# A change to a kernel

A Trainium2 kernel in raw Bass for eight cores. Each change is traced through the code before it is run; then its result is given, and at the end why.

## The inputs

From the reference program:

~~~python
D_MODEL = 1024
BATCH = 16
SEQ = 2048
DEPTH = 1
RET_HEADS = 4
RET_DK = 128
RET_DV = 256
RET_CHUNK = 128
NSA_HEADS = 8
NSA_KV_GROUPS = 2
NSA_GROUP_HEADS = NSA_HEADS // NSA_KV_GROUPS
NSA_DK = 64
CMP_BLOCK = 32
CMP_STRIDE = 16
CMP_HIDDEN = 256
SEL_BLOCK = 64
SEL_TOPK = 8
WINDOW = 512
D_FF = 2816
CONV_W = 3
EPS = 1e-6
NEG = -1e30
FORCE = 1e9
IN_SIZES = (RET_HEADS * RET_DK, RET_HEADS * RET_DK, RET_HEADS * RET_DV, RET_HEADS * RET_DV,
            NSA_HEADS * NSA_DK,
            NSA_KV_GROUPS * NSA_DK, NSA_KV_GROUPS * NSA_DK, NSA_KV_GROUPS * NSA_DK,
            NSA_KV_GROUPS * NSA_DK, NSA_KV_GROUPS * NSA_DK, NSA_KV_GROUPS * NSA_DK,
            3 * NSA_HEADS, D_MODEL, D_MODEL)
N_IN = sum(IN_SIZES)
def setup_inputs(seed: int = 0) -> dict:
    key = jax.random.key(seed)
    ks = jax.random.split(key, 24)
    f32 = jnp.float32
    def nrm(k, shape, fan_in):
        return jax.random.normal(k, shape, f32) * (fan_in ** -0.5)
    def gain(k, shape):
        return 1.0 + 0.01 * jax.random.normal(k, shape, f32)
    L = DEPTH
    return {
        "x": jax.random.normal(ks[0], (BATCH, SEQ, D_MODEL), f32),
        "norm_mix": gain(ks[1], (L, D_MODEL)),
        "w_in": nrm(ks[2], (L, D_MODEL, N_IN), D_MODEL),
        "ret_gn_g": gain(ks[3], (L, RET_HEADS * RET_DV)),
        "cmp_pos_k": 0.02 * jax.random.normal(ks[4], (L, CMP_BLOCK, NSA_DK), f32),
        "cmp_w1_k": nrm(ks[5], (L, CMP_BLOCK * NSA_DK, CMP_HIDDEN), CMP_BLOCK * NSA_DK),
        "cmp_b1_k": 0.01 * jax.random.normal(ks[6], (L, CMP_HIDDEN), f32),
        "cmp_w2_k": nrm(ks[7], (L, CMP_HIDDEN, NSA_DK), CMP_HIDDEN),
        "cmp_pos_v": 0.02 * jax.random.normal(ks[8], (L, CMP_BLOCK, NSA_DK), f32),
        "cmp_w1_v": nrm(ks[9], (L, CMP_BLOCK * NSA_DK, CMP_HIDDEN), CMP_BLOCK * NSA_DK),
        "cmp_b1_v": 0.01 * jax.random.normal(ks[10], (L, CMP_HIDDEN), f32),
        "cmp_w2_v": nrm(ks[11], (L, CMP_HIDDEN, NSA_DK), CMP_HIDDEN),
        "w_ret_o": nrm(ks[12], (L, RET_HEADS * RET_DV, D_MODEL), RET_HEADS * RET_DV),
        "w_nsa_o": nrm(ks[13], (L, NSA_HEADS * NSA_DK, D_MODEL), NSA_HEADS * NSA_DK),
        "w_out": nrm(ks[14], (L, D_MODEL, D_MODEL), D_MODEL),
        "norm_ffn": gain(ks[15], (L, D_MODEL)),
        "w_up": nrm(ks[16], (L, D_MODEL, 2 * D_FF), D_MODEL),
        "conv_w": nrm(ks[17], (L, CONV_W, D_FF), CONV_W),
        "conv_b": 0.01 * jax.random.normal(ks[18], (L, D_FF), f32),
        "w_down": nrm(ks[19], (L, D_FF, D_MODEL), D_FF),
        "norm_final": gain(ks[20], (D_MODEL,)),
    }
~~~

## The kernel

This version passes the check below. Parts that the changes do not touch are left out, as marked.

~~~python
import contextlib
import numpy as np
import ml_dtypes
import concourse.bass as bass
import concourse.mybir as mybir
from concourse.bass_utils import run_bass_kernel_spmd
F32 = mybir.dt.float32
BF16 = mybir.dt.bfloat16
ALU = mybir.AluOpType
AF = mybir.ActivationFunctionType
AXX = mybir.AxisListType.X
S_LEN = 2048
D = 1024
DFF = 2816
NFC = DFF // 128
EPS = 1e-6
N_IN = 6424
O_RQ, O_RK, O_RV, O_RG, O_NQ, O_KCR, O_VCR, O_KS, O_VS, O_KW, O_VW, O_NG, O_GA, O_GB = (
    0, 512, 1024, 2048, 3072, 3584, 3712, 3840, 3968, 4096, 4224, 4352, 4376, 5400)
TT = 256
NSEQ = 2
NTOK = NSEQ * S_LEN
NTL = NTOK // TT
TPS = S_LEN // TT
class Lane:
    def __init__(self, eng, own=None):
        self.e = eng
        self.seen = {}
        self.own = own
        self.n = 0
    def wait_ge(self, sem, value):
        if value > self.seen.get(sem.name, 0):
            self.seen[sem.name] = value
            self.e.wait_ge(sem, value)
    def settle(self, ins):
        self.n += 1
        ins.then_inc(self.own, 1)
        self.e.wait_ge(self.own, self.n)
def ordinals(order, *kinds):
    out = {}
    for lab in order:
        if lab[0] in kinds:
            out[lab] = len(out) + 1
    return out
def running(order, kinds, of):
    out = [0]
    for lab in order:
        if lab[0] in kinds:
            out.append(out[-1] + of.get(lab[0], 0))
    return out
# ... lines 51 to 98 left out
class Prog:
    def __init__(self):
        self.nc = bass.Bass("TRN2", target_bir_lowering=False)
        self.in_names = []
        self.uid = 0
    def din(self, name, shape, dt=F32):
        self.in_names.append(name)
        return self.nc.dram_tensor(name, list(shape), dt, kind="ExternalInput").ap()
    def sb(self, name, shape, dt):
        self.uid += 1
        return self.st.enter_context(self.nc.sbuf_tensor(f"s{self.uid}_{name}", list(shape), dt))
    def sem(self, name):
        return self.sst.enter_context(self.nc.semaphore(name))
    def build(self):
# ... lines 113 to 131 left out
        self.cd = {}
# ... lines 133 to 135 left out
        self.out = nc.dram_tensor("out", [NTOK, D], F32, kind="ExternalOutput").ap()
        self.x1_scr = nc.dram_tensor("x1_scr", [NTOK, D], F32, kind="Internal").ap()
        self.ma_scr = nc.dram_tensor("ma_scr", [128, 8 * NTOK], BF16, kind="Internal").ap()
        self.mav = self.ma_scr.rearrange("p (c n) -> p c n", c=8)
        self.hT_scr = nc.dram_tensor("hT_scr", [128, 8, NTOK], BF16, kind="Internal").ap()
        self.wup_scr = nc.dram_tensor("wup_scr", [NFC, 128, 2048], BF16, kind="Internal").ap()
        self.wdn_scr = nc.dram_tensor("wdn_scr", [DFF, D], BF16, kind="Internal").ap()
        self.k_scr = nc.dram_tensor("k_scr", [128, 4, NTOK], BF16, kind="Internal").ap()
        self.w1_scr = nc.dram_tensor("w1_scr", [2, 128, 4096], BF16, kind="Internal").ap()
        self.wnq_scr = nc.dram_tensor("wnq_scr", [128, 4096], BF16, kind="Internal").ap()
        self.wno_scr = nc.dram_tensor("wno_scr", [128, 4096], BF16, kind="Internal").ap()
        self.wgb_scr = nc.dram_tensor("wgb_scr", [128, 8192], BF16, kind="Internal").ap()
        self.wout_scr = nc.dram_tensor("wout_scr", [128, 8192], BF16, kind="Internal").ap()
        self.vs_scr = nc.dram_tensor("vs_scr", [128, NTOK // 128, 130], BF16, kind="Internal").ap()
        self.vw_scr = nc.dram_tensor("vw_scr", [128, NTOK // 128, 130], BF16, kind="Internal").ap()
        with contextlib.ExitStack() as st, contextlib.ExitStack() as sst:
            self.st, self.sst = st, sst
            self.banks = [st.enter_context(nc.psum_tensor(f"psf{i}", [128, 512], F32)) for i in range(7)]
# ... lines 154 to 171 left out
            with contextlib.ExitStack() as st2, nc.psum_tensor("psbA", [128, 1024], BF16) as self.psb:
# ... lines 173 to 175 left out
            with contextlib.ExitStack() as outer:
# ... lines 177 to 181 left out
                with contextlib.ExitStack() as st2, nc.psum_tensor("bank7", [128, 512], F32) as self.bank7:
                    self.st = st2
                    self.pass_b()
                with contextlib.ExitStack() as st2, nc.psum_tensor("psbF", [128, 1024], BF16) as self.psb:
# ... lines 186 to 189 left out
    def alloc_x(self, n):
        self.junk = self.sb("junk", [128, D], BF16)
        self.xt = [self.sb(f"xt{i}", [128, D], F32) for i in range(4)]
        self.xn = [self.sb(f"xn{i}", [128, D], BF16) for i in range(n)]
    def load(self, lane, n, dst, src):
        lane.wait_ge(self.s_load[n % 8], 16 * (n // 8))
        lane.e.dma_start(out=dst, in_=src).then_inc(self.s_load[n % 8], 16)
    def landed(self, lane, upto):
        for j in range(8):
            lane.wait_ge(self.s_load[j], 16 * ((upto - j + 7) // 8))
    def load_cr(self, eng, s, k):
        for g in range(2):
            src = self.k_scr.rearrange("p k n -> k p n")[k, g * 64:(g + 1) * 64, :]
            src = src[:, s * S_LEN:(s + 1) * S_LEN]
            eng.dma_start(out=self.CR[k][0:64, g, :], in_=src).then_inc(self.s_cr[s][k], 16)
            eng.dma_start(out=self.CR[k][64:128, g, :].rearrange("p (t x) -> p t x", t=TPS)[:, :, 0:240],
                          in_=src.rearrange("p (t x) -> p t x", t=TPS)[:, :, 16:256]).then_inc(self.s_cr[s][k], 16)
    def hidden(self, eng, bank, k, nch, pairs):
        cr = self.CR[k].rearrange("p g (t q c) -> p g t q c", t=TPS, q=16)
        dst = bank[:, 0:256].rearrange("p (g t c) -> p g t c", g=2, t=TPS)
        for p in pairs:
            w = self.w1s[k][:, p, nch * 128:(nch + 1) * 128]
            q = 2 * (p % 8)
            if p < 8:
                ins = eng.matmul(dst, lhsT=w, rhs=cr[:, :, :, q, :], start=(p == 0), stop=False, skip_group_check=True)
            else:
                eng.matmul(dst[:, :, :, 0:15], lhsT=w, rhs=cr[:, :, :, q, 1:16], start=False, stop=(p == 15), skip_group_check=True)
                ins = eng.matmul(dst[:, :, 0:TPS - 1, 15], lhsT=w, rhs=cr[:, :, 1:TPS, q, 0], start=False, stop=(p == 15), skip_group_check=True)
        return ins
    def pass_a(self):
# ... lines 220 to 248 left out
        R = self.sb("R", [128, 4, 256], F32)
# ... lines 250 to 254 left out
        SG = self.SG
# ... lines 256 to 259 left out
        hidT = [self.sb(f"hidT{k}", [128, 2, 2, 127], BF16) for k in range(2)]
        def project(t):
            out = [("tr", t, 0), ("tr", t, 1)]
            out += [("q", t, 0), ("k", t, 0), ("q", t, 1), ("k", t, 1)]
            out += [("v", t, 0, 0), ("v", t, 0, 1), ("zt", t, 0), ("g", t, 0, 0), ("g", t, 0, 1)]
            out += [("v", t, 1, 0), ("v", t, 1, 1), ("zt", t, 1), ("g", t, 1, 0), ("g", t, 1, 1)]
            return out
        order = [("sq", k // 2, k % 2) for k in range(4)]
        halves = [project(t) for t in range(2)]
        for t in range(2):
            order += [("xn", t, 0), ("xn", t, 1)] + halves[t][0:6]
        for half in halves:
            order += half[6:9] + half[11:14]
        for half in halves:
            order += half[9:11] + half[14:16]
        for t in range(NTL):
            fill = []
            if 1 <= t < NTL - 1:
                fill += [("sq", t + 1, 0), ("sq", t + 1, 1)]
            fill += [("key", t, 0), ("key", t, 1), ("val", t, 0)]
            if 1 <= t < NTL - 1:
                fill += [("xn", t + 1, 0), ("xn", t + 1, 1)]
            ya = [("ya", t - 1, cc) for cc in range(4)] if t >= 1 else []
            if t >= 1:
                fill += [("rot", t - 1, 1)]
            fill += [("val", t, 1)] + ya[0:1]
            new = project(t + 1) if 1 <= t < NTL - 1 else []
            fill += new[0:1] + ya[1:3] + new[1:2] + ya[3:4] + [("ga", t, 0)] + new[2:]
            fill += [("ga", t, 1), ("rot", t, 0), ("ga", t, 2), ("ga", t, 3)]
            core = []
            for c in range(2):
                core += [("inner", t, c), ("mix", t, c), ("kv", t, c, 0), ("kv", t, c, 1), ("norm", t, c)]
            n = 0
            for i, lab in enumerate(core):
                order.append(lab)
                upto = ((i + 1) * len(fill) + len(core) - 1) // len(core)
                order += fill[n:upto]
                n = max(n, upto)
        t = NTL - 1
        order += [("pos", t, k, nch) for k in range(2) for nch in range(2)]
        for s in range(NSEQ):
            order += [("hid", t, s, k, nch) for k in range(2) for nch in range(2)] + [("cmp", t, s, k) for k in range(2)]
            if s == 0:
                order += [("rot", t, 1)] + [("ya", t, cc) for cc in range(4)]
        GEN = ("q", "k", "v", "g", "ga", "key", "val", "ya", "pos", "hid", "cmp")
        gi = ordinals(order, *GEN)
        gen_act = running(order, GEN, {"q": 1, "k": 1, "v": 1, "g": 1, "ga": 1, "key": 1, "val": 1, "hid": 1, "cmp": 1})
        gen_dve = running(order, GEN, {"q": 1, "g": 1, "ya": 1, "pos": 1})
        ti = ordinals(order, "tr", "rot", "zt")
        tr_act = running(order, ("tr", "rot", "zt"), {"tr": 1})
        tr_dve = running(order, ("tr", "rot", "zt"), {"rot": 1, "zt": 1})
        ki = ordinals(order, "kv")
        s_act, s_dve, s_pool = self.sem("r_act"), self.sem("r_dve"), self.sem("r_pool")
# ... lines 313 to 324 left out
        def pe_body(eng):
            pe = Lane(eng)
            def gen_bank(lab):
                i = gi[lab]
                if i > 3:
                    pe.wait_ge(s_ga, gen_act[i - 3])
                    pe.wait_ge(s_gd, gen_dve[i - 3])
                return gen[(i - 1) % 3]
            def tr_bank(lab):
                pe.wait_ge(s_ta, tr_act[ti[lab] - 1])
                pe.wait_ge(s_td, tr_dve[ti[lab] - 1])
            def h_ready(t):
                pe.wait_ge(s_ta, tr_act[ti[("tr", t, 1)]])
            pe.wait_ge(s_const, 32)
            for lab in order:
# ... lines 340 to 376 left out
                elif kind in ("ga", "ya"):
# ... lines 378 to 382 left out
                    else:
                        self.landed(pe, 12)
                        pe.wait_ge(s_td, tr_dve[ti[("rot", t, 1)]])
                        w, rhs = wro, roT
                    for dc in range(2):
# ... lines 388 to 473 left out
        def act_body(eng):
            act = Lane(eng, s_act)
            for lab in order:
# ... lines 477 to 486 left out
                elif kind == "tr":
                    sub = lab[2]
                    act.wait_ge(s_tr, ti[lab])
                    if t >= 2:
                        act.wait_ge(s_gen, gi[("ga", t - 2, 3)])
                        act.wait_ge(s_h[b], 16 * (t // 2))
                    eng.copy(out=hTs[b][:, :, sub * 128:(sub + 1) * 128], in_=psb[:].rearrange("p (k j) -> p k j", k=8)).then_inc(s_ta, 1)
# ... lines 494 to 510 left out
                elif kind == "ga":
                    cc = lab[2]
                    if t >= 1:
                        act.wait_ge(s_gd, gen_dve[gi[("ya", t - 1, cc)]])
                    eng.activation(out=sga[:, 2 * cc:2 * cc + 2, :], in_=bank[:, :].rearrange("p (a n) -> p a n", a=2), func=AF.Sigmoid).then_inc(s_ga, 1)
                elif kind == "key":
# ... lines 517 to 556 left out
        def dve_body(eng):
# ... lines 558 to 565 left out
            for lab in order:
# ... lines 567 to 594 left out
                elif kind == "g":
# ... lines 596 to 598 left out
                    if t >= 2:
                        dve.wait_ge(s_tr, ti[("rot", t - 2, 1)])
                    eng.tensor_tensor(out=sgs[b][:, c, half * 512:(half + 1) * 512], in0=sig[m % 2][:], in1=bank[:, :], op=ALU.mult).then_inc(s_gd, 1)
                elif kind == "inner":
# ... lines 603 to 642 left out
                elif kind == "rot":
                    c = lab[2]
                    dve.wait_ge(s_tr, ti[lab])
                    if t >= 1:
                        dve.wait_ge(s_gen, gi[("ya", t - 1, 3)])
                    eng.tensor_tensor(out=roT[:, :, c * 128:(c + 1) * 128], in0=psb[:].rearrange("p (k j) -> p k j", k=8),
                                      in1=gng[:].unsqueeze(2).to_broadcast([128, 8, 128]), op=ALU.mult).then_inc(s_td, 1)
                elif kind == "ya":
                    cc = lab[2]
                    dve.wait_ge(s_gen, gi[lab])
                    dve.wait_ge(s_ga, gen_act[gi[("ga", t, cc)]])
                    dve.wait_ge(s_st, 16 * t)
                    eng.tensor_tensor(out=maT[:, 2 * cc:2 * cc + 2, :], in0=sga[:, 2 * cc:2 * cc + 2, :], in1=bank[:, :].rearrange("p (a n) -> p a n", a=2), op=ALU.mult).then_inc(s_gd, 1)
        def pool_body(eng):
            pool = Lane(eng, s_pool)
            pool.settle(eng.memset(mhalf[:], -0.5))
            wi = self.w_in.rearrange("(k p) n -> p k n", p=128)
            wo = self.w_ret_o.rearrange("(k p) n -> p k n", p=128)
            wu = self.w_up.rearrange("(k p) (h f c) -> k h p f c", p=128, h=2, c=128)
            us = self.wup_scr.rearrange("f p (h k c) -> k h p f c", h=2, k=8)
            for i in range(6):
                self.load(pool, i, wr[:, :, i * 512:(i + 1) * 512], wi[:, :, i * 512:(i + 1) * 512])
            for lab in order:
                kind, t = lab[0], lab[1]
                if kind == "sq":
                    k = 2 * t + lab[2]
                    pool.wait_ge(s_sq, k + 1)
                    pool.settle(eng.tensor_scalar(out=ss[k % 4][:], in0=ss[k % 4][:], scalar1=EPS, scalar2=None, op0=ALU.add))
                    eng.tensor_tensor(out=ss[k % 4][:], in0=ss[k % 4][:], in1=mhalf[:, 0:1], op=ALU.pow).then_inc(s_rs, 1)
                    if k == 3:
                        for i, (c0, c1) in enumerate(((0, 512), (512, 792))):
                            self.load(pool, 6 + i, wkv[:, :, c0:c1], wi[:, :, O_KCR + c0:O_KCR + c1])
                        for i in range(2):
                            self.load(pool, 8 + i, wga[:, :, i * 512:(i + 1) * 512], wi[:, :, O_GA + i * 512:O_GA + (i + 1) * 512])
                        for i in range(2):
                            self.load(pool, 10 + i, wro[:, :, i * 512:(i + 1) * 512], wo[:, :, i * 512:(i + 1) * 512])
                    if 2 <= t < 10:
                        kc, h = t - 2, lab[2]
                        self.load(pool, 12 + 3 * kc + h, us[kc, h], wu[kc, h])
                        if h == 1:
                            rows = slice(kc * 352, (kc + 1) * 352)
                            self.load(pool, 14 + 3 * kc, self.wdn_scr[rows, :], self.w_down[rows, :])
                    if (t, lab[2]) == (10, 0):
                        for k in range(2):
                            for nch in range(2):
                                self.load(pool, self.w_c + 2 * k + nch, w2[k][:, nch, :], self.w2[k][nch * 128:(nch + 1) * 128, :])
                    elif (t, lab[2]) == (10, 1):
                        for k in range(2):
                            self.load(pool, self.w_c + 4 + k, self.w1_scr[k].rearrange("q (p n) -> q p n", p=16), self.w1[k].rearrange("(p q) n -> q p n", q=128))
                    elif t == 11:
                        g = lab[2]
                        for r in range(4):
                            col = O_NQ + (g * 4 + r) * 64
                            self.load(pool, self.w_c + 6 + 4 * g + r, self.wnq_scr.rearrange("p (k r g d) -> p k r g d", k=8, r=4, g=2)[:, :, r, g, :], wi[:, :, col:col + 64])
                    elif (t, lab[2]) == (12, 0):
                        self.load(pool, self.w_c + 14, self.wno_scr.rearrange("p (k n) -> p k n", k=4), self.w_nsa_o.rearrange("(k p) n -> p k n", p=128))
                    elif (t, lab[2]) == (12, 1):
                        self.load(pool, self.w_c + 15, self.wgb_scr.rearrange("p (k n) -> p k n", k=8), wi[:, :, O_GB:O_GB + D])
                    elif (t, lab[2]) == (13, 0):
                        self.load(pool, self.w_c + 16, self.wout_scr.rearrange("p (k n) -> p k n", k=8), self.w_out.rearrange("(k p) n -> p k n", p=128))
                elif kind == "kv" and lab[3] == 0:
                    n = 2 * t + lab[2]
                    pool.wait_ge(s_var, n + 1)
                    pool.settle(eng.tensor_scalar(out=mv[:, :, 2], in0=mv[:, :, 1], scalar1=EPS, scalar2=None, op0=ALU.add))
                    eng.tensor_tensor(out=mv[:, :, 2], in0=mv[:, :, 2], in1=mhalf[:, 0:4], op=ALU.pow).then_inc(s_std, 1)
            self.landed(pool, self.n_load)
        def sp_body(eng):
            sp = Lane(eng)
            for k in range(4):
                eng.dma_start(out=xt[k][:], in_=self.x[k * 128:(k + 1) * 128, :]).then_inc(s_x[k], 16)
                if k == 1:
                    for dst, src in ((gmix, self.g_mix_row), (ident, self.ident_d)):
                        eng.dma_start(out=dst[:], in_=src).then_inc(s_const, 16)
            for dst, src in ((xi, self.cd["c_xi"]), (zeta, self.cd["c_zeta"]), (dmt, self.cd["c_dmt"]), (gng, self.gng)):
                eng.dma_start(out=dst[:], in_=src).then_inc(s_con2, 16)
            for k in range(2):
                eng.dma_start(out=b1[k][:], in_=self.b1[k]).then_inc(s_c2, 16)
                eng.dma_start(out=posf[k][:], in_=self.posT[k]).then_inc(s_c2, 16)
            sp.wait_ge(s_one, 1)
            for s in range(NSEQ):
                for g in range(2):
                    eng.dma_start(out=self.KCM[s][g][(96, 32)[g]:(100, 36)[g], 0:127], in_=self.cd["c_caug"]).then_inc(self.s_kc, 16)
                    eng.dma_start(out=self.VCO[s][g][0:127, 64:97], in_=self.cd["c_ovl"]).then_inc(self.s_kc, 16)
            for lab in order:
                kind, t = lab[0], lab[1]
                b = t % 2
                ts = slice(t * TT, (t + 1) * TT)
                if lab == ("inner", NTL - 1, 0):
                    sp.wait_ge(s_gen, gi[("g", NTL - 1, 1, 1)])
                    self.landed(sp, self.n_load)
                    for b2 in range(2):
                        sp.wait_ge(s_kv[b2], 48 * 4)
                    for k in range(2):
                        eng.dma_start(out=self.w1s[k].rearrange("p q n -> p (q n)"), in_=self.w1_scr[k]).then_inc(self.s_w1, 16)
                        self.load_cr(eng, 0, k)
                    eng.dma_start(out=self.AR[:, 0:4096], in_=self.wnq_scr).then_inc(self.s_wn, 16)
                    eng.dma_start(out=self.AR[:, 4096:8192], in_=self.wno_scr).then_inc(self.s_wn, 16)
                elif lab in (("hid", NTL - 1, 0, 1, 0), ("rot", NTL - 1, 1)):
                    k = 0 if kind == "hid" else 1
                    sp.wait_ge(s_gen, gi[("hid", NTL - 1, 0, k, 1)])
                    for b2 in range(2):
                        sp.wait_ge(s_kv[b2], 48 * (NTL // 2))
                    self.load_cr(eng, 1, k)
                if kind == "sq" and t >= 2:
                    k = 2 * t + lab[2]
                    sp.wait_ge(s_xn, k - 3)
                    eng.dma_start(out=xt[k % 4][:], in_=self.x[k * 128:(k + 1) * 128, :]).then_inc(s_x[k % 4], 16)
                elif kind == "tr" and lab[2] == 1:
                    sp.wait_ge(s_ta, tr_act[ti[lab]])
                    eng.dma_start(out=self.hT_scr[:, :, ts], in_=hTs[b][:]).then_inc(s_h[b], 16)
                elif kind == "val" and lab[2] == 1:
                    sp.wait_ge(s_ga, gen_act[gi[lab]])
                    eng.dma_start(out=self.k_scr[:, :, ts], in_=kst[b][:]).then_inc(s_kv[b], 16)
                    eng.dma_start(out=self.vs_scr[:, 2 * t:2 * t + 2, :], in_=vst[b][:, 0, :, :, :].rearrange("p s g d -> p s (g d)")).then_inc(s_kv[b], 16)
                    eng.dma_start(out=self.vw_scr[:, 2 * t:2 * t + 2, :], in_=vst[b][:, 1, :, :, :].rearrange("p s g d -> p s (g d)")).then_inc(s_kv[b], 16)
                elif kind == "ya" and lab[2] == 3:
                    sp.wait_ge(s_gd, gen_dve[gi[lab]])
                    eng.dma_start(out=self.mav[:, :, ts], in_=maT[:]).then_inc(s_st, 16)
            sp.wait_ge(s_st, 16 * NTL)
            for b in range(2):
                sp.wait_ge(s_h[b], 16 * (NTL // 2))
                sp.wait_ge(s_kv[b], 48 * (NTL // 2))
        with nc.Block() as block:
            block.tensor(pe_body)
            block.scalar(act_body)
            block.vector(dve_body)
            block.gpsimd(pool_body)
            block.sync(sp_body)
    def at(self, n, sub):
        s, i = ((1, 15 - n), (0, n))[sub]
        return s, i, 16 * s + i
    def qev(self, n, rr):
        return ("qea" if rr == 0 else "qev", n, rr)
    def b_order(self):
        LA, RING = 3, 7
        SLACK = 0.3
        LAT = 0.2
        order, fin, free = [], {}, {"SP": 0.0, "PE": 0.0, "ACT": 0.0, "DVE": 0.0, "POOL": 0.0}
        waiting = []
        starts, ends = [], {}
        def settle_others(now):
            while True:
                best = None
                for w in waiting:
                    if all(f in fin for f in w[3]):
                        at = max([free[w[1]]] + [fin[f] for f in w[3]])
                        ready = max([0.0] + [fin[f] for f in w[3]])
                        if ready <= now and (best is None or ready < best[0]):
                            best = (ready, at, w)
                if best is None:
# ... lines 793 to 798 left out
        def ready_at(item):
            lab, us, follow, group, others = item
            f = list(follow)
            if group is not None and group not in ends:
                if len(starts) >= 3:
                    f.append(ends[starts[-3]])
            if any(x not in fin for x in f):
                return None
            return max([0.0] + [fin[x] for x in f])
        def take(item):
            lab, us, follow, group, others = item
            at = max(free["PE"], ready_at(item))
            settle_others(at)
            if group is not None and group not in ends:
                starts.append(group)
                ends[group] = group[1]
            order.append(lab)
            free["PE"] = at + us
            fin[lab] = at + us + LAT
            waiting.extend(others)
        def run(main, begin, end):
            kinds = [[list(main)], [list(s) for s in begin], [list(s) for s in end]]
            total = [max(1e-9, sum(i[1] for s in k for i in s)) for k in kinds]
            did = [0.0, 0.0, 0.0]
            while any(s for k in kinds for s in k):
                now = free["PE"]
                settle_others(now)
                heads = [(w, s) for w, k in enumerate(kinds) for s in k if s]
                ok = [(w, s, ready_at(s[0])) for w, s in heads]
                ok = [(w, s, r) for w, s, r in ok if r is not None]
                if not ok:
                    nxt = [max([0.0] + [fin[f] for f in w[3]]) for w in waiting if all(f in fin for f in w[3])]
                    free["PE"] = max(now, min(nxt)) + 1e-6
                    continue
                soon = [x for x in ok if x[2] + (SLACK if x[0] else 0.0) <= now]
                if soon:
                    pick = min(soon, key=lambda x: did[x[0]] / total[x[0]])
                else:
                    nxt = [max([0.0] + [fin[f] for f in w[3]]) for w in waiting if all(f in fin for f in w[3])]
                    nxt = [x for x in nxt if x > now]
                    pick = min(ok, key=lambda x: x[2])
                    if nxt and min(nxt) < pick[2]:
                        free["PE"] = min(nxt) + 1e-6
                        continue
                w, s, _ = pick
                did[w] += s[0][1]
                take(s.pop(0))
        def pairs_of(n):
            out = []
            for p in self.pairs[n]:
# ... lines 849 to 852 left out
                acc = p[:4]
                masked = j == i or (sel == 0 and i >= 4 and j == i - 4)
                prev = [("X",) + self.plist[m - 3]] if m >= 3 else []
                ring = [("C",) + self.plist[m - RING]] if m >= RING else []
# ... lines 857 to 888 left out
        def group(name, pieces, us, follow, engine, ev, ev_us, more=()):
            out = []
            for i in range(pieces):
                lab = name + (i,)
                last = i == pieces - 1
                others = [(ev, engine, ev_us, [lab])] + list(more) if last else []
                out.append((lab, us, follow if i == 0 else [], (name, ev), others))
            return out
# ... lines 897 to 951 left out
    def pass_b(self):
# ... lines 953 to 956 left out
        KD = (100, 128)
        QROW = (slice(0, 64), slice(64, 128))
        SROW = (slice(64, 96), slice(0, 32))
        AROW = (slice(96, 100), slice(32, 36))
        KST = [[self.KV0[:, g * S_LEN:(g + 1) * S_LEN] for g in range(2)], [self.sb(f"KST1{g}", [128, S_LEN], BF16) for g in range(2)]]
        KWT = [[self.KV0[:, (2 + g) * S_LEN:(3 + g) * S_LEN] for g in range(2)], [self.sb(f"KWT1{g}", [128, S_LEN], BF16) for g in range(2)]]
# ... lines 963 to 968 left out
        cmask = self.sb("cmask", [128, 2048], BF16)
        caus = self.sb("caus", [128, 128], BF16)
        far = self.sb("far", [128, 128], BF16)
        impB = self.sb("impB", [128, 512], BF16)
# ... lines 973 to 977 left out
        SELB = [self.sb(f"SELB{i}", [128, 96], BF16) for i in range(2)]
# ... lines 979 to 1007 left out
        GEN = {"q": 2, "gb": 2, "wo": 2, "no": 1, "otr": 1, "c_score": 1, "c_pi": 1, "c_po": 1, "c_selT": 1}
        gs, ge = {}, {}
        for lab in order:
# ... lines 1011 to 1016 left out
        reader = {"c_score": "c_exp", "c_pi": "c_imp", "c_po": "c_o", "c_selT": "c_sel", "gb": "gbev", "no": "noev", "wo": "woev", "otr": "otrev"}
        ga = ordinals(order, "c_exp", "qea", "gbev")
        gd = ordinals(order, "qev", "c_imp", "c_o", "c_sel", "noev", "woev", "otrev")
        cmi = ordinals(order, "c_mask")
        cti = ordinals(order, "c_top")
        noi = ordinals(order, "noev")
        mgi = ordinals(order, "merge")
        nsi = ordinals(order, "nso")
        gbi = ordinals(order, "gbev")
        at_noi = {v: k for k, v in noi.items()}
        last_pair = {n: max(pi[("A",) + p] for p in self.pairs[n]) for n in range(NTL)}
        s_act, s_dve = self.sem("a_act"), self.sem("a_dve")
        s_c, s_zero = self.sem("a_c"), self.sem("a_zero")
        s_h = [self.sem(f"a_h{i}") for i in range(3)]
        s_x = [self.sem(f"a_x{i}") for i in range(2)]
        s_m, s_wb = self.sem("a_m"), self.sem("a_wb")
        s_ks = [self.sem(f"a_ks{i}") for i in range(NSEQ)]
        s_qa = [self.sem(f"a_qa{i}") for i in range(2)]
        s_gen, s_ga, s_gd = self.sem("a_gen"), self.sem("a_ga"), self.sem("a_gd")
        s_cm, s_ct = self.sem("a_cm"), self.sem("a_ct")
        s_sc, s_exp, s_mask, s_pv = self.sem("a_sc"), self.sem("a_exp"), self.sem("a_mask"), self.sem("a_pv")
        s_fin, s_add, s_nso, s_mer = self.sem("a_fin"), self.sem("a_add"), self.sem("a_nso"), self.sem("a_mer")
        s_o = [self.sem(f"a_o{i}") for i in range(2)]
        def pe_body(eng):
            pe = Lane(eng)
            def gen_bank(g):
                i = gs[g]
                if i > 3:
                    was = g_list[i - 4]
                    ev = self.qev(*was[1:]) if was[0] == "q" else (reader[was[0]],) + was[1:]
                    if ev in ga:
                        pe.wait_ge(s_ga, ga[ev])
                    else:
                        pe.wait_ge(s_gd, gd[ev])
                return gen[(i - 1) % 3]
            def q_ready(n):
                pe.wait_ge(s_qa[n % 2], 64 * (n // 2 + 1))
                for rr in range(2):
                    ev = self.qev(n, rr)
                    if ev in ga:
                        pe.wait_ge(s_ga, ga[ev])
                    else:
                        pe.wait_ge(s_gd, gd[ev])
            pe.wait_ge(s_zero, 1)
            for lab in order:
                kind, n = lab[0], lab[1]
# ... lines 1063 to 1090 left out
                elif kind in ("c_pi", "c_po"):
                    sub = lab[2]
                    s, i, _ = self.at(n, sub)
                    nb = min(127, 8 * i + 8)
                    c0, c1 = (64, 97) if kind == "c_pi" else (0, 64)
                    bank = gen_bank(g_id)
# ... lines 1097 to 1102 left out
                    ins.then_inc(s_gen, 1)
                elif kind == "c_selT":
                    sub = lab[2]
                    bank = gen_bank(g_id)
                    pe.wait_ge(s_ct, cti[("c_top", n, sub)])
                    eng.matmul(bank[0:96, 0:128], lhsT=SELB[sub][:, :], rhs=ident[:, :], start=True, stop=True).then_inc(s_gen, 1)
                elif kind == "A":
                    _, _, sub, g, sel, j = lab
                    s = self.at(n, sub)[0]
                    p = pi[lab]
                    KT = (KST if sel else KWT)[s][g]
                    q_ready(n)
                    pe.wait_ge(s_ks[s], 16 * 12)
                    pe.wait_ge(s_gd, gd[("c_sel", n, sub)])
                    pe.wait_ge(s_exp, p - 3)
                    eng.matmul(scb[(p - 1) % 3][:, :].rearrange("p (r t) -> p r t", r=4), lhsT=KT[0:KD[g], j * 128:(j + 1) * 128],
                               rhs=QTs[b][g][0:KD[g], :, sub * 128:(sub + 1) * 128], start=True, stop=True).then_inc(s_sc, 1)
                elif kind == "C":
                    _, _, sub, g, sel, j = lab
                    s, i, _ = self.at(n, sub)
                    p = xi[("X",) + lab[1:]]
                    first, last = self.first[lab[1:5]] == lab[1:], self.last[lab[1:5]] == lab[1:]
                    d = di[("D",) + lab[1:5]]
                    V1 = (VS1 if sel else VW1)[s]
                    if first:
# ... lines 1128 to 1131 left out
                    for r in range(4):
                        ins = eng.matmul(acc[(d - 1) % 2][:, r * 65:(r + 1) * 65], lhsT=pe_[(p - 1) % 7][:, r * 128:(r + 1) * 128], rhs=V1[:, j, g, :],
                                         start=(first and r == 0), stop=last, skip_group_check=True)
                    ins.then_inc(s_pv, 1)
                elif kind == "otr":
# ... lines 1137 to 1187 left out
                    eng.activation(out=sgb[(m - 1) % 2][:], in_=gen[(gs[src] - 1) % 3][:, :], func=AF.Tanh, scale=0.5).then_inc(s_ga, 1)
                elif kind == "X":
                    p = xi[lab]
                    act.wait_ge(s_sc, p)
                    if p > 7:
                        act.wait_ge(s_pv, vi[("C",) + self.plist[p - 8]])
                    eng.activation(out=pe_[(p - 1) % 7][:], in_=scb[(p - 1) % 3][:, :], func=AF.Exp, scale=0.125).then_inc(s_exp, 1)
        def dve_body(eng):
            dve = Lane(eng, s_dve)
            for bb in range(2):
                for g in range(2):
                    eng.memset(QTs[bb][g][(64, 0)[g]:(96, 64)[g], :, :], 0.0)
            for s in range(NSEQ):
                eng.memset(KWT[s][0][64:96, :], 0.0)
                eng.memset(KWT[s][1][0:64, :], 0.0)
                eng.memset(KST[s][1][32:64, :], 0.0)
            for k in range(2):
                ins = eng.memset(SELB[k][:], 0.0)
            ins.then_inc(s_zero, 1)
            for lab in order:
                kind, n = lab[0], lab[1]
                b = n % 2
                if kind == "qev":
                    rr = lab[2]
                    src = ("q", n, rr)
                    bank = gen[(gs[src] - 1) % 3]
                    dve.wait_ge(s_gen, ge[src])
                    if n >= 2:
                        dve.wait_ge(s_sc, last_pair[n - 2])
                    for g in range(2):
                        ins = eng.tensor_copy(out=QTs[b][g][QROW[g], 2 * rr:2 * rr + 2, :], in_=bank[QROW[g], :].rearrange("p (a n) -> p a n", a=2))
                    ins.then_inc(s_gd, 1)
                elif kind == "c_mask":
                    sub = lab[2]
                    i = self.at(n, sub)[1]
                    nb = min(127, 8 * i + 8)
                    pe3 = cpe[sub][0:nb, :, :].rearrange("p g (r t) -> p (g r) t", r=4)
                    dve.wait_ge(s_c, 64)
                    for g in range(2):
                        dve.wait_ge(s_ga, ga[("c_exp", n, sub, g)])
                    eng.tensor_tensor(out=pe3, in0=pe3, in1=cmask[0:nb, i * 128:(i + 1) * 128].unsqueeze(1).to_broadcast([nb, 8, 128]), op=ALU.mult).then_inc(s_cm, 1)
                elif kind == "c_imp":
                    sub = lab[2]
# ... lines 1231 to 1298 left out
                elif kind == "noev":
                    cc = lab[2]
                    src, m = ("no", n, cc), noi[lab]
                    dve.wait_ge(s_gen, ge[src])
                    dve.wait_ge(s_ga, ga[("gbev", n, cc)])
                    dve.wait_ge(s_mer, m - 2)
                    eng.scalar_tensor_tensor(out=tmb[(m - 1) % 2][:], in0=sgb[(gbi[("gbev", n, cc)] - 1) % 2][:], scalar=1.0, in1=gen[(gs[src] - 1) % 3][:, :],
                                             op0=ALU.add, op1=ALU.mult).then_inc(s_gd, 1)
                elif kind == "woev":
                    sub, half = lab[2], lab[3]
                    src = ("wo", n, sub, half)
                    k = 2 * n + sub
                    xs = xt[k % 2][:, half * 512:(half + 1) * 512]
                    dve.wait_ge(s_gen, ge[src])
                    dve.wait_ge(s_x[k % 2], 16 * (k // 2 + 1))
                    eng.tensor_tensor(out=xs, in0=xs, in1=gen[(gs[src] - 1) % 3][:, :], op=ALU.add).then_inc(s_gd, 1)
        def pool_body(eng):
            pool = Lane(eng)
            for lab in order:
                kind, n = lab[0], lab[1]
                b = n % 2
                if kind == "S":
                    _, _, sub, g, sel = lab
                    d = di[("D",) + lab[1:]]
                    dst = ONSs[b][sub][:, g * 4:(g + 1) * 4, :]
                    pool.wait_ge(s_fin, d)
                    pool.wait_ge(s_gd, gd[("c_o", n, sub)])
                    pool.wait_ge(s_add, si[lab] - 1)
                    eng.tensor_tensor(out=dst, in0=dst, in1=ft[(d - 1) % 2][:], op=ALU.add).then_inc(s_add, 1)
                elif kind == "nso":
                    sub = lab[2]
                    pool.wait_ge(s_add, si[("S", n, sub, 1, 1)])
                    if n >= 1:
                        pool.wait_ge(s_gen, ge[("otr", n - 1, sub)])
                    eng.tensor_copy(out=nso[:, sub, :], in_=ONSs[b][sub][:].rearrange("p h d -> p (h d)")).then_inc(s_nso, 1)
                elif kind == "merge":
                    cc = lab[2]
                    m = noi[("noev", n, cc)]
                    pool.wait_ge(s_gd, gd[("noev", n, cc)])
                    pool.wait_ge(s_m, 32 * (n + 1))
                    eng.tensor_tensor(out=maT[:, cc:cc + 2, :], in0=tmb[(m - 1) % 2][:].rearrange("p (a n) -> p a n", a=2), in1=maT[:, cc:cc + 2, :], op=ALU.add).then_inc(s_mer, 1)
        def sp_body(eng):
            sp = Lane(eng)
            def load_keys(s, g, KT, d):
                src = self.k_scr.rearrange("p k n -> k p n")[d, g * 64:(g + 1) * 64, :]
                eng.dma_start(out=KT[s][g][QROW[g], :], in_=src[:, s * S_LEN:(s + 1) * S_LEN]).then_inc(s_ks[s], 16)
                eng.dma_start(out=KT[s][g][AROW[g], :], in_=self.cd["c_kaug"]).then_inc(s_ks[s], 16)
                if KT is KST:
                    eng.dma_start(out=KT[s][g][SROW[g], :], in_=self.cd["c_ehot"]).then_inc(s_ks[s], 16)
            def load_values(s, V, scr):
                eng.dma_start(out=V[s][:].rearrange("p k g d -> p k (g d)"), in_=scr[:, s * 16:(s + 1) * 16, :]).then_inc(s_ks[s], 16)
            def halves(dst, scr, n, sem):
                for sub in range(2):
                    c0 = self.at(n, sub)[2] * 128
                    eng.dma_start(out=dst[:, :, sub * 128:(sub + 1) * 128], in_=scr[:, :, c0:c0 + 128]).then_inc(sem, 16)
            def positions(n):
                for sub in range(2):
                    c0 = self.at(n, sub)[1] * 128
                    for g in range(2):
                        eng.dma_start(out=QTs[n % 2][g][AROW[g], :, sub * 128:(sub + 1) * 128], in_=qaug[g * 4:(g + 1) * 4, :, c0:c0 + 128]).then_inc(s_qa[n % 2], 16)
            halves(hTs[0], self.hT_scr, 0, s_h[0])
            sp.wait_ge(s_zero, 1)
            positions(0)
            eng.dma_start(out=cmask[0:127, :], in_=self.cd["c_cmask"]).then_inc(s_c, 16)
            for dst, src in ((caus, "c_caus"), (far, "c_far"), (impB, "c_impB")):
                eng.dma_start(out=dst[:], in_=self.cd[src]).then_inc(s_c, 16)
            for s in (1, 0):
                for g in range(2):
                    load_keys(s, g, KWT, 3)
                    load_keys(s, g, KST, 2)
                load_values(s, VW1, self.vw_scr)
                load_values(s, VS1, self.vs_scr)
            halves(hTs[1], self.hT_scr, 1, s_h[1])
            eng.dma_start(out=wgb[:].rearrange("p k n -> p (k n)"), in_=self.wgb_scr).then_inc(s_wb, 16)
            eng.dma_start(out=wout[:].rearrange("p k n -> p (k n)"), in_=self.wout_scr).then_inc(s_wb, 16)
            for lab in order:
                kind, n = lab[0], lab[1]
                if kind == "ldw":
                    for f in (2 * n - 8, 2 * n - 7):
                        eng.dma_start(out=self.wups[f], in_=self.wup_scr[f]).then_inc(self.s_wf[f], 16)
                elif kind == "ldx":
                    sub = lab[2]
                    r0 = self.at(n, sub)[2] * 128
                    sp.wait_ge(s_o[sub], 16 * n)
                    eng.dma_start(out=xt[sub][:], in_=self.x[r0:r0 + 128, :]).then_inc(s_x[sub], 16)
                elif kind == "ldm":
                    if n >= 1:
                        sp.wait_ge(s_gen, ge[("wo", n - 1, 1, 1)])
                    halves(maT, self.mav, n, s_m)
                elif kind == "ldh" and n >= 2:
                    if n >= 3:
                        sp.wait_ge(s_gen, ge[("gb", n - 3, 6)])
                        sp.wait_ge(s_gen, ge[("q", n - 3, 1)])
                    halves(hTs[n % 3], self.hT_scr, n, s_h[n % 3])
                elif kind == "ldq" and n >= 1:
                    if n >= 2:
                        sp.wait_ge(s_sc, last_pair[n - 2])
                    positions(n)
                elif kind == "woev":
                    sub = lab[2]
                    r0 = self.at(n, sub)[2] * 128
                    if gd[lab] == max(gd[("woev", n, sub, h)] for h in range(2)):
                        sp.wait_ge(s_gd, gd[lab])
                        eng.dma_start(out=self.x1_scr[r0:r0 + 128, :], in_=xt[sub][:]).then_inc(s_o[sub], 16)
            for k in range(2):
                sp.wait_ge(s_o[k], 16 * NTL)
        with nc.Block() as block:
            block.tensor(pe_body)
# ... lines 1407 to 1410 left out
    def pass_f(self):
# ... lines 1412 to 1457 left out
        for lab in order:
# ... lines 1459 to 1464 left out
        for lab in order:
# ... lines 1466 to 1475 left out
        s_act, s_dve, s_pool = self.sem("f_act"), self.sem("f_dve"), self.sem("f_pool")
        s_c, s_g = self.sem("f_c"), self.sem("f_g")
# ... lines 1478 to 1485 left out
            def bank(lab):
                m = bank_of[lab]
                if m >= 7:
                    pe.wait_ge(s_rd, done[m - 7])
                return banks[m % 7]
# ... lines 1491 to 1520 left out
        def act_body(eng):
            act = Lane(eng, s_act)
            for lab in order:
# ... lines 1524 to 1535 left out
                elif kind == "conv":
                    fc = lab[2]
                    pa = banks[bank_of[("a", t, fc)] % 7]
                    act.wait_ge(s_c, 48)
                    act.wait_ge(s_a, ui[("up", t, fc)])
                    if t >= 1:
# ... lines 1542 to 1562 left out
        def pool_body(eng):
            pool = Lane(eng, s_pool)
            for lab in order:
                if lab[0] in ("sq", "fsq"):
                    k = 2 * lab[1] + lab[2]
                    v = ss[k % 4] if lab[0] == "sq" else fss[k % 2]
                    pool.wait_ge(s_sq, pi[lab])
                    pool.settle(eng.tensor_scalar(out=v[:], in0=v[:], scalar1=EPS, scalar2=None, op0=ALU.add))
                    eng.tensor_tensor(out=v[:], in0=v[:], in1=mhalf[:, 0:1], op=ALU.pow).then_inc(s_rs, 1)
        def dve_body(eng):
            dve = Lane(eng, s_dve)
            for lab in order:
# ... lines 1575 to 1582 left out
                elif kind == "conv":
                    fc = lab[2]
                    pa = banks[bank_of[("a", t, fc)] % 7]
                    t1 = t1r[(xi[lab] - 1) % 3]
                    dve.wait_ge(s_c, 48)
                    dve.wait_ge(s_t1, xi[lab])
                    dve.settle(eng.scalar_tensor_tensor(out=t1[:], in0=pa[:, 1:1 + TT], scalar=cw[:, fc * 3 + 1:fc * 3 + 2], in1=t1[:], op0=ALU.mult, op1=ALU.add))
# ... lines 1590 to 1607 left out
        def sp_body(eng):
# ... lines 1609 to 1612 left out
            for dst, src in ((cw, self.convw), (cb, self.convb), (gfin, self.g_fin)):
                eng.dma_start(out=dst[:], in_=src).then_inc(s_c, 16)
            for fc in range(8, NFC):
                eng.dma_start(out=wups[fc], in_=self.wup_scr[fc]).then_inc(self.s_wf[fc], 16)
# ... lines 1617 to 1620 left out
            for lab in order:
                kind, t = lab[0], lab[1]
                if kind == "sq" and t >= 1:
                    k = 2 * t + lab[2]
                    sp.wait_ge(s_ob, k - 3)
                    eng.dma_start(out=xt[k % 4][:], in_=self.x1_scr[k * 128:(k + 1) * 128, :]).then_inc(s_x[k % 4], 16)
                elif kind == "fin":
                    k = 2 * t + lab[2]
                    sp.wait_ge(s_ob, k + 1)
                    eng.dma_start(out=self.out[k * 128:(k + 1) * 128, :], in_=osb[k % 2][:]).then_inc(s_o[k % 2], 16)
            for i in range(2):
                sp.wait_ge(s_o[i], 16 * NTL)
        with nc.Block() as block:
            block.tensor(pe_body)
# ... lines 1635 to 1668 left out
_CACHE = {}
# ... lines 1670 to 1685 left out
~~~

## The check

Each version is built for the chip and then run in the instruction-level simulator with its race detector on. The run must end, and the outputs must be finite and agree with the reference within bounds. A version can fail by a data race, a semaphore race, a deadlock, NaN or inf, wrong values, a read of memory that it has not written, or a refusal by the build. The simulator fills memory that was never written with NaN and refuses most reads of bytes that still belong to an earlier tile.

## Change 1, to the kernel above

~~~diff
--- before.py
+++ after.py
@@ -276,16 +276,16 @@
             fill = []
             if 1 <= t < NTL - 1:
                 fill += [("sq", t + 1, 0), ("sq", t + 1, 1)]
-            fill += [("key", t, 0), ("key", t, 1), ("val", t, 0)]
-            if 1 <= t < NTL - 1:
+            fill += [("key", t, 0), ("val", t, 0), ("val", t, 1)]
+            if t >= 1:
+                fill += [("rot", t - 1, 1)]
+            fill += [("key", t, 1)]
+            new = project(t + 1) if 1 <= t < NTL - 1 else []
+            if new:
                 fill += [("xn", t + 1, 0), ("xn", t + 1, 1)]
             ya = [("ya", t - 1, cc) for cc in range(4)] if t >= 1 else []
-            if t >= 1:
-                fill += [("rot", t - 1, 1)]
-            fill += [("val", t, 1)] + ya[0:1]
-            new = project(t + 1) if 1 <= t < NTL - 1 else []
-            fill += new[0:1] + ya[1:3] + new[1:2] + ya[3:4] + [("ga", t, 0)] + new[2:]
-            fill += [("ga", t, 1), ("rot", t, 0), ("ga", t, 2), ("ga", t, 3)]
+            fill += ya[0:1] + new[0:1] + ya[1:3] + new[1:2] + ya[3:4] + [("ga", t, 0)] + new[2:] + [("ga", t, 1)]
+            fill += [("rot", t, 0), ("ga", t, 2), ("ga", t, 3)]
             core = []
             for c in range(2):
                 core += [("inner", t, c), ("mix", t, c), ("kv", t, c, 0), ("kv", t, c, 1), ("norm", t, c)]
@@ -1026,7 +1026,7 @@
         at_noi = {v: k for k, v in noi.items()}
         last_pair = {n: max(pi[("A",) + p] for p in self.pairs[n]) for n in range(NTL)}
         s_act, s_dve = self.sem("a_act"), self.sem("a_dve")
-        s_c, s_zero = self.sem("a_c"), self.sem("a_zero")
+        s_c, s_zero, s_kz = self.sem("a_c"), self.sem("a_zero"), self.sem("a_kz")
         s_h = [self.sem(f"a_h{i}") for i in range(3)]
         s_x = [self.sem(f"a_x{i}") for i in range(2)]
         s_m, s_wb = self.sem("a_m"), self.sem("a_wb")
@@ -1112,6 +1112,7 @@
                     p = pi[lab]
                     KT = (KST if sel else KWT)[s][g]
                     q_ready(n)
+                    pe.wait_ge(s_kz, 2 - s)
                     pe.wait_ge(s_ks[s], 16 * 12)
                     pe.wait_ge(s_gd, gd[("c_sel", n, sub)])
                     pe.wait_ge(s_exp, p - 3)
@@ -1197,10 +1198,6 @@
             for bb in range(2):
                 for g in range(2):
                     eng.memset(QTs[bb][g][(64, 0)[g]:(96, 64)[g], :, :], 0.0)
-            for s in range(NSEQ):
-                eng.memset(KWT[s][0][64:96, :], 0.0)
-                eng.memset(KWT[s][1][0:64, :], 0.0)
-                eng.memset(KST[s][1][32:64, :], 0.0)
             for k in range(2):
                 ins = eng.memset(SELB[k][:], 0.0)
             ins.then_inc(s_zero, 1)
@@ -1314,6 +1311,10 @@
                     eng.tensor_tensor(out=xs, in0=xs, in1=gen[(gs[src] - 1) % 3][:, :], op=ALU.add).then_inc(s_gd, 1)
         def pool_body(eng):
             pool = Lane(eng)
+            for s in (1, 0):
+                eng.memset(KWT[s][0][64:96, :], 0.0)
+                eng.memset(KST[s][1][32:64, :], 0.0)
+                eng.memset(KWT[s][1][0:64, :], 0.0).then_inc(s_kz, 1)
             for lab in order:
                 kind, n = lab[0], lab[1]
                 b = n % 2
@@ -1342,7 +1343,6 @@
             def load_keys(s, g, KT, d):
                 src = self.k_scr.rearrange("p k n -> k p n")[d, g * 64:(g + 1) * 64, :]
                 eng.dma_start(out=KT[s][g][QROW[g], :], in_=src[:, s * S_LEN:(s + 1) * S_LEN]).then_inc(s_ks[s], 16)
-                eng.dma_start(out=KT[s][g][AROW[g], :], in_=self.cd["c_kaug"]).then_inc(s_ks[s], 16)
                 if KT is KST:
                     eng.dma_start(out=KT[s][g][SROW[g], :], in_=self.cd["c_ehot"]).then_inc(s_ks[s], 16)
             def load_values(s, V, scr):
@@ -1357,10 +1357,10 @@
                     for g in range(2):
                         eng.dma_start(out=QTs[n % 2][g][AROW[g], :, sub * 128:(sub + 1) * 128], in_=qaug[g * 4:(g + 1) * 4, :, c0:c0 + 128]).then_inc(s_qa[n % 2], 16)
             halves(hTs[0], self.hT_scr, 0, s_h[0])
+            eng.dma_start(out=cmask[0:127, :], in_=self.cd["c_cmask"]).then_inc(s_c, 16)
             sp.wait_ge(s_zero, 1)
             positions(0)
-            eng.dma_start(out=cmask[0:127, :], in_=self.cd["c_cmask"]).then_inc(s_c, 16)
-            for dst, src in ((caus, "c_caus"), (far, "c_far"), (impB, "c_impB")):
+            for dst, src in ((impB, "c_impB"), (caus, "c_caus"), (far, "c_far")):
                 eng.dma_start(out=dst[:], in_=self.cd[src]).then_inc(s_c, 16)
             for s in (1, 0):
                 for g in range(2):
@@ -1368,6 +1368,10 @@
                     load_keys(s, g, KST, 2)
                 load_values(s, VW1, self.vw_scr)
                 load_values(s, VS1, self.vs_scr)
+                sp.wait_ge(s_kz, 2 - s)
+                for g in range(2):
+                    for KT in (KWT, KST):
+                        eng.dma_start(out=KT[s][g][AROW[g], :], in_=self.cd["c_kaug"]).then_inc(s_ks[s], 16)
             halves(hTs[1], self.hT_scr, 1, s_h[1])
             eng.dma_start(out=wgb[:].rearrange("p k n -> p (k n)"), in_=self.wgb_scr).then_inc(s_wb, 16)
             eng.dma_start(out=wout[:].rearrange("p k n -> p (k n)"), in_=self.wout_scr).then_inc(s_wb, 16)
~~~

### Trace

1. Hunks, in order.
 - Hunk 1 (pass_a `fill`): per tile, `key 0, key 1, val 0, xn, rot(t-1,1), val 1, ya0...` becomes `key 0, val 0, val 1, rot(t-1,1), key 1, xn, ya0...`. It touches `gi`, the `gen_act` look-ups, the three rotating gen banks, and every program that walks `order` (kst, vst, xn, roT).
 - Hunk 2: new semaphore `s_kz`.
 - Hunk 3: PE label "A" waits `s_kz >= 2 - s`.
 - Hunk 4: the DVE memsets of KWT/KST go away.
 - Hunk 5: the same memsets go to the Pool engine, s = 1 first, with `s_kz` incremented on the third of each s.
 - Hunk 6: the `c_kaug` DMA leaves `load_keys`.
 - Hunk 7: the cmask load moves ahead of the `s_zero` wait; impB goes before caus and far.
 - Hunk 8: the four `c_kaug` DMAs per s come after `sp.wait_ge(s_kz, 2 - s)`.

2. New operands in hunk 5. Pool memsets of SBUF rows 64:96, 32:64 and 0:64 are bf16 in SBUF, which Pool may write. Each s has three memsets and one increment, on the last. Does that increment cover the first two? The Trainium skill's GPSIMD page says completion needs all eight cores, and that each core starts the next instruction when it has finished its share of the previous one. The third memset's completion therefore follows each core's earlier shares. Values: after s = 1 the semaphore is 1, after s = 0 it is 2. The waits `2 - s` ask 1 for s = 1 and 2 for s = 0. These agree.

3. Row overlaps in pass_b. AROW is 96:100 for g = 0 and 32:36 for g = 1. The Pool memset of `KWT[s][1][0:64]` covers 32:36, and so does `KST[s][1][32:64]`. Can `c_kaug` be overwritten by the zeros? Hunk 8 issues it only after `s_kz` has reached the count for that s, so it lands on top of the zeros. The DMAs that do not wait on `s_kz` write QROW (0:64 for g = 0, 64:128 for g = 1) and SROW (KST 64:96 for g = 0, 0:32 for g = 1). The memsets cover KWT g0 64:96, KWT g1 0:64 and KST g1 32:64. None of those meets QROW or SROW of the same tensor.

4. Count of `s_ks[s]`, which PE wants at 16 * 12. `load_keys` now gives KWT 1 and KST 2 per g, so 6 over two groups. The values add 2 and the late `c_kaug` adds 4. The total is 12, equal to the constant. The A matmul reads rows 0:100 (g = 0) or 0:128 (g = 1). For KWT g0: 0:64 key, 64:96 zero, 96:100 kaug. For KWT g1: 0:64 zero with kaug at 32:36, 64:128 key. KST g0: 0:64 key, 64:96 ehot, 96:100 kaug. KST g1: 0:32 ehot, 32:64 zero with kaug, 64:128 key. All are written, under the `s_kz` and `s_ks` waits.

5. Can the SP wait on `s_kz` deadlock? The Pool memsets are the first lines of `pool_body` and wait on nothing, so it is always met. `s_zero` is still incremented by the last SELB memset, after the QTs memsets that `positions` overlaps.

6. Hunk 7. Total of `s_c` is cmask 16 plus three of 16, giving 64; the printed reader `dve.wait_ge(s_c, 64)` asks for all four, so their order does not matter to it. Other readers of caus and far are in left-out lines. The early cmask DMA writes only cmask.

7. Hunk 1, the rot move. `rot(t-1,1)` needs `norm(t-1,1)`, the last core label of tile t-1. It still sits after the whole core of tile t-1. roT columns 128:256 are rewritten by DVE after `s_gen >= gi[("ya", t-2, 3)]`, which lies in tile t-1's fill. Then `ya(t-1, cc)` waits `s_td` for `rot(t-1,1)`, still earlier in order. This closes.

8. Hunk 1, xn and tr. `tr(t+1,0)` is `new[0:1]`, still after both xn labels of t+1. The SP load of xt at `sq` waits `s_xn >= k - 3`, i.e. xn of two tiles' halves earlier (k-4), long past in order. `new` has the same condition as the old test (`1 <= t < NTL - 1`). At t = 0 and t = 15 `new` is empty and xn is skipped, as before.

9. Hunk 1, key and val, traced through SP. The store sits on the label val with lab[2] == 1:
 `sp.wait_ge(s_ga, gen_act[gi[lab]])` then `eng.dma_start(out=self.k_scr[:, :, ts], in_=kst[b][:])`.
 `kst[b]` goes to `k_scr[:, :, ts]`, four planes of 256 tokens. One gen bank holds 512 fp32, two such planes, so the planes KCR, VCR, KS, KW take two key labels, `key 0` and `key 1`. `gen_act` gives each key and each val one ACT increment. In the old order key 0, key 1, val 0, val 1 meant `gen_act[val 1]` counted both keys.

10. The new order by number, tile 0. Suppose `s_ga` has count G before key 0; other ACT-evacuated labels interleaved do not change the point. key 0 gives G+1, val 0 G+2, val 1 G+3, and key 1 G+4 at the earliest. SP waits for G+3 only. Does another wait on SP cover key 1? Between the val 1 label and the DMA there is no other line, and SP reaches it directly. `rot(t-1,1)` and key 1 come later in `order`, so nothing SP has waited for earlier counts key 1 either.

11. Is there an ordering from the other side, ACT holding key 1 back until the store is done? The body of `elif kind == "key":` in act_body is left out. An ACT guard for buffer reuse would be about the tile two earlier with the same b. Were it to hold for the current store instead, the k_scr planes of key 1 would be stale, so no version of that line makes the store right. On the printed lines the DMA reads all of `kst[b]` while the writer of half of it is one or more labels later on PE and ACT, with no semaphore between.

12. Same at a middle tile, t = 7, b = 1: SP stores `kst[1]` after val(7,1); key(7,1) is written after. The half read by the DMA holds tile 5's KS/KW data or partly tile 7's. At t = 0 and t = 1 that half of kst was not written by any earlier tile. At t = 15 the same pattern holds, and `load_keys` in pass_b would use those planes. The vst stores are fine, since val 0 and val 1 precede and are counted.

13. Weighing. The pass_b move closes on its counts and rows. The pass_a reorder leaves the store of `kst[b]` unordered with the ACT evacuation of key 1 on every tile, starting at t = 0. The DMA read and the ACT write of the same SBUF bytes with no edge between them is a data race on any schedule; wrong or NaN keys would be its consequence. The race detector is expected to report it first, at the first tiles. The remaining uncertainty is the unseen key line and whether the uninitialised read at tile 0 would be reported instead.

Verdict before the run: it fails with a data race (chance of passing: 4 in 100).

### Result

The version read memory that it had not written, or went out of bounds.

~~~text
RuntimeError: Attempt to read data for sbuf tensor s52_kst0 (id: 57) accessed memory that's partially uninitialized
~~~

## Trying a fix

Steps 9 to 12 found this fault. `kst0` in the message is `kst[0]`, which SP stores at `("val", 0, 1)` before `("key", 0, 1)` is counted. The store must follow the last of four labels; moving its trigger there keeps the new order and covers `vst` too.

~~~diff
--- before.py
+++ after.py
@@ -751,5 +751,5 @@
                     sp.wait_ge(s_ta, tr_act[ti[lab]])
                     eng.dma_start(out=self.hT_scr[:, :, ts], in_=hTs[b][:]).then_inc(s_h[b], 16)
-                elif kind == "val" and lab[2] == 1:
+                elif kind == "key" and lab[2] == 1:
                     sp.wait_ge(s_ga, gen_act[gi[lab]])
                     eng.dma_start(out=self.k_scr[:, :, ts], in_=kst[b][:]).then_inc(s_kv[b], 16)
~~~

At `("key", t, 1)` the count `gen_act[gi[lab]]` includes both keys and both vals, so all of `kst[b]` and `vst[b]` is written. Each tile still adds 48 to `s_kv[b]`, and the waits for 48 * 4 and 48 * (NTL // 2) come after the stores they need. The risk is a left-out wait for the weights or for buffer reuse that relied on key 1 preceding val 0, or a second fault in pass_b; both look unlikely. Chance of passing: 85 in 100.

The patched version failed with a data race.

~~~text
RaceCondition: Serialization hazard (Pool instruction with Q7 core 0 writing SBUF partitions 32-47 then Pool instruction with Q7 core 2 writing SBUF partitions 32-47): the earlier instruction is Pool instruction #188 and engine Pool is only synchronized with Pool instructions through #186 when the current instruction issues; two Q7 cores both reading, or both writing, the same 16 SBUF partitions at the same time can corrupt data and hang the Pool engine (seen on trn2 hardware). Make the Pool engine wait for the earlier instruction's completion before it issues the current one.
Earlier instruction:
I-25018 :  PL Memset out=[dt.bfloat16@s75_KST11_set+65536:[[2048, 32], [1, 2048]]] mode=Const constant=0 
Current instruction:
I-25019 :  PL Memset out=[dt.bfloat16@s77_KWT11_set:[[2048, 64], [1, 2048]]] mode=Const constant=0  update:S[a_kz]++1
~~~

### A second try, on top of the first

The first fault is gone, and one that it hid now shows: pass_a's store is past, and the message is about pass_b. `KST[1][1][32:64]` starts at partition 32, so core 0 writes partitions 32-47; `KWT[1][1][0:64]` starts at 0, so core 2 writes them. Pool has waited only through #186, and the earlier memset is #188. The change moved these memsets from DVE to `pool_body` with no wait between them. The same slip recurs when s = 0's KST memset follows s = 1's KWT memset, and the last memsets precede the Pool loop, likely on full-height tiles. A repair must make Pool wait for each memset. `settle` on `s_kz` does this at all six; each s then adds 3, so both readers need `3 * (2 - s)`.

~~~diff
--- before.py
+++ after.py
@@ -1113,5 +1113,5 @@
                     KT = (KST if sel else KWT)[s][g]
                     q_ready(n)
-                    pe.wait_ge(s_kz, 2 - s)
+                    pe.wait_ge(s_kz, 3 * (2 - s))
                     pe.wait_ge(s_ks[s], 16 * 12)
                     pe.wait_ge(s_gd, gd[("c_sel", n, sub)])
@@ -1311,9 +1311,9 @@
                     eng.tensor_tensor(out=xs, in0=xs, in1=gen[(gs[src] - 1) % 3][:, :], op=ALU.add).then_inc(s_gd, 1)
         def pool_body(eng):
-            pool = Lane(eng)
+            pool = Lane(eng, s_kz)
             for s in (1, 0):
-                eng.memset(KWT[s][0][64:96, :], 0.0)
-                eng.memset(KST[s][1][32:64, :], 0.0)
-                eng.memset(KWT[s][1][0:64, :], 0.0).then_inc(s_kz, 1)
+                pool.settle(eng.memset(KWT[s][0][64:96, :], 0.0))
+                pool.settle(eng.memset(KST[s][1][32:64, :], 0.0))
+                pool.settle(eng.memset(KWT[s][1][0:64, :], 0.0))
             for lab in order:
                 kind, n = lab[0], lab[1]
@@ -1369,5 +1369,5 @@
                 load_values(s, VW1, self.vw_scr)
                 load_values(s, VS1, self.vs_scr)
-                sp.wait_ge(s_kz, 2 - s)
+                sp.wait_ge(s_kz, 3 * (2 - s))
                 for g in range(2):
                     for KT in (KWT, KST):
~~~

Every memset has finished before Pool issues its next instruction, so no two cores meet on one block of partitions, in the six or in the loop after them. `s_kz` reads 3 after s = 1 and 6 after s = 0, matching `3 * (2 - s)`. Increments 4 to 6 are ordered after the third, so the wait for 3 is safe. Pool waits only on itself, so no deadlock arises. What remains is a later fault in left-out readers. Chance of passing: 88 in 100.

The patched version passed the check.

The passing run confirms both repairs together on the simulator; the patched version was not run on a chip. It cures both faults. "A repair must make Pool wait for each memset" is too strong: rows 64:96 and 32:64 share no partition, so no settle is needed between them. The patch gives up that overlap and delays the `vst` stores to `key 1`. The "full-height tiles" were a guess at left-out lines.

## Why change 1 failed

Two rules decide the case. The first is in the code: a wait does not cover what the signalling engine does after the last increment that its count includes. Before the change, val 1 came last of the four labels, so `gen_act[gi[lab]]` at val 1 included both keys. ACT increments in queue order, so a wait at the label that is now last, key 1, includes all four.

The second is the Q7 rule. In a Pool instruction the cores are counted from the operand's start partition, and consecutive Pool instructions are no barrier between cores. Memsets at rows 32:64 and 0:64 use different cores for partitions 32-47 and for 48-63, and the two can write at the same time unless Pool waits between them. Before the change these memsets ran on DVE, where no Q7 cores are involved.

A chip would be harmed too. No printed wait orders the DMA read against ACT's write, so `k_scr` can receive unwritten bytes, or an earlier tile's, which pass_b's `load_keys` then reads. The hazard of two cores on the same partitions is real on trn2. No run on a chip is shown.

The trace in hindsight. Steps 9 to 12 reached the right lines for the first fault. Step 13 is false in two places, and the verdict's "data race" repeats the first. It says "The race detector is expected to report it first", though step 12 had written that at t = 0 "that half of kst was not written by any earlier tile". With the check's rule on never-written memory, the first store is the refused read. The last sentence of step 13 had left this outcome open.

Step 13 also says "The pass_b move closes on its counts and rows". The next run refuted this. Step 2 asked whether the last increment covers the earlier memsets, and that holds: 64:96 and 32:64 each use cores 0 and 1, and 0:64 uses cores 0 to 3. It did not ask which core serves which partitions. Step 3 compared the memsets with the DMAs, not with each other, though hunk 5 prints all three row ranges.

The forecast for the first patch called a second fault in pass_b unlikely. The first message could not bear on that, since the run had stopped in pass_a.

To carry over. When labels in an order list move, recheck each store keyed to one of them: the waits or drains before it must still cover the last write of every byte it reads. For the first use of such a buffer, ask whether the missing producer leaves it never written.
